# A change to a kernel

A Trainium2 kernel in Tile. Each change is traced through the code before it is run; then its result is given, and at the end why.

## The inputs

From the reference program:

~~~python
D_MODEL = 2048
BATCH = 1
SEQ = 256
DEPTH = 2
CHUNK = 64
Q_BLOCK = 128
NORM_EPS = 1e-6
A_HEADS = 8
A_HEAD_DIM = 128
IDX_HEADS = 16
IDX_DIM = 64
TOPK_MAX = 256
POOL_WINDOWS = (2, 4, 8, 16)
POOL_GROUP = 256
POOL_WIDTH = POOL_GROUP * len(POOL_WINDOWS)
C_HEADS = 8
Q_LORA = 512
KV_LORA = 256
QK_NOPE = 128
QK_ROPE = 64
V_HEAD = 128
ROPE_THETA = 10000.0
LRU_WIDTH = 1024
LRU_BLOCKS = 8
LRU_CONV = 4
LRU_C = 8.0
D_FF = 4096
FFN_CONV = 3
A_WIDTH = A_HEADS * A_HEAD_DIM
AB_IN = 3 * A_WIDTH + IDX_HEADS * IDX_DIM + IDX_DIM + IDX_HEADS + POOL_WIDTH
AB_OUT = A_WIDTH + POOL_WIDTH
CD_IN = Q_LORA + KV_LORA + QK_ROPE + 2 * LRU_WIDTH
CD_OUT = C_HEADS * V_HEAD + LRU_WIDTH
N_EVEN = (DEPTH + 1) // 2
N_ODD = DEPTH // 2
D_MIX = D_MODEL
N_GROUPS = 4
GROUP_W = D_MIX // N_GROUPS
HEAD_DIM = 128
N_HEADS = GROUP_W // HEAD_DIM
DIFF_QK_DIM = HEAD_DIM // 2
MOBA_BLOCK = 256
MOBA_TOPK = 3
MOBA_Q_CHUNK = 64
GLA_DK = HEAD_DIM // 2
GLA_DV = HEAD_DIM
GLA_RANK = 16
def setup_inputs(seed=0):
    out = dict(first_inputs(seed))
    for name, value in second_inputs(seed + 1).items():
        if name != "x":
            out[name + "_2"] = value
    return out
def setup_inputs(seed=0):
    import zlib
    import numpy as np
    out = dict(_drawn_inputs(seed))
    spreads = {}
    factors = {'q_norm_g': 4.454,
     'kv_norm_g': 3.309,
     'lru_ba': 5.176,
     'norm_g_2': 4.965,
     'fox_fb_2': 64.0,
     'diff_lam_2': 8.0,
     'diff_norm_g_2': 8.0,
     'gla_ba_2': 7.293,
     'gla_norm_g_2': 8.0,
     'final_norm_g_2': 7.681}
    for name, (base, spread) in spreads.items():
        noise = np.random.default_rng([zlib.crc32(name.encode()), seed]).standard_normal(out[name].shape)
        drawn = base * np.exp(spread * noise) if base else spread * noise
        out[name] = jnp.asarray(drawn.astype(out[name].dtype))
    for name, factor in factors.items():
        out[name] = (out[name] * factor).astype(out[name].dtype)
    return out
~~~

## The kernel

This version passes the check below. Parts that the changes do not touch are left out, as marked.

~~~python
import math
from contextlib import ExitStack
import numpy as np
import concourse.bass as bass
import concourse.tile as tile
from concourse import mybir
from concourse._compat import with_exitstack
F32 = mybir.dt.float32
F32R = mybir.dt.float32r
I32 = mybir.dt.int32
U8 = mybir.dt.uint8
AF = mybir.ActivationFunctionType
OP = mybir.AluOpType
P = 128
T = 256
DM = 2048
KT = DM // P
DFF = 4096
NEG = -3.0e38
TAKEN = -3.3e38
OFF = -1.0e30
EPS = 1e-6
MAGIC = float(0x5F3759DF)
N_SUB = 899
EVAC = 600
SEG = {}
# ... lines 27 to 31 left out
    SEG[_n] = _o
    _o += _w
PRM = {}
# ... lines 35 to 43 left out
NPRM = _o
CST = {}
# ... lines 46 to 49 left out
NCST = _o
# ... lines 51 to 71 left out
):
    nc = tc.nc
    PS = bass.MemoryType.PSUM
    cp = ctx.enter_context(tc.tile_pool(name="cp", bufs=1))
    ap_ = ctx.enter_context(tc.tile_pool(name="actp", bufs=13))
    rawp = ctx.enter_context(tc.tile_pool(name="rawp", bufs=5))
    hlp = ctx.enter_context(tc.tile_pool(name="hlp", bufs=4))
    wk = ctx.enter_context(tc.tile_pool(name="wk", bufs=8))
    sm = ctx.enter_context(tc.tile_pool(name="sm", bufs=6))
    pp = ctx.enter_context(tc.tile_pool(name="pp", bufs=4, space=PS))
    pa = ctx.enter_context(tc.tile_pool(name="pa", bufs=4, space=PS))
    V, S, G, TE = nc.vector, nc.scalar, nc.gpsimd, nc.tensor
    def a8(dt=F32, shape=None):
        return ap_.tile(shape or [P, 8, T], dt, tag="a8", name="a8")
    def w2(dt=F32, shape=None):
        return wk.tile(shape or [P, 2, T], dt, tag="w2", name="w2")
    def small(n, tag="s8", dt=F32):
        return sm.tile([P, n], dt, tag=tag, name=tag)
    prm_t = cp.tile([P, NPRM], F32, name="prm_t")
    cst_t = cp.tile([P, NCST], F32, name="cst_t")
    x_t = cp.tile([P, KT, T], F32, name="x_t")
    def pc(name, i=0, n=1):
        o, w = PRM[name]
        return prm_t[:, o + i : o + i + n]
    def cc(name):
        o, w = CST[name]
        return cst_t[:, o : o + w]
    raw0 = [rawp.tile([P, 1024], F32, tag="raw", name="raw") for _ in range(5)]
    with tc.high_priority(offset=3000):
# ... lines 101 to 116 left out
    def new_sub():
        with tc.high_priority(offset=3000):
# ... lines 119 to 121 left out
            else:
                r = rawp.tile([P, 1024], F32, tag="raw", name="raw")
                nc.sync.dma_start(r, wpk[n])
            h = hlp.tile([P, 1024], F32R, tag="h", name="h")
            l = hlp.tile([P, 1024], F32R, tag="l", name="l")
            for a in (slice(0, 256), slice(256, 1024)) if n == 0 else (slice(0, 1024),):
                S.activation(out=h[:, a], in_=r[:, a], func=AF.Copy)
                V.tensor_tensor(out=l[:, a], in0=r[:, a], in1=h[:, a].bitcast(F32), op=OP.subtract)
            ws["h"], ws["l"], ws["u"] = h, l, 0
            ws["n"] = n + 1
    def blk(key, units=1):
        if ws["u"] == 8:
            new_sub()
        u = ws["u"]
        assert u + units <= 8
        plan.append((ws["n"] - 1, u, key))
        ws["u"] = u + units
        return ws["h"][:, u * P : (u + units) * P], ws["l"][:, u * P : (u + units) * P]
    def projT(ks, cols, key, xs, evac, hooks={}, hold=False):
        nb = (len(cols) + 1) // 2
        pts = [pp.tile([P, 2, T], F32, tag="pp", name="pp") for _ in range(nb)]
        for i, k in enumerate(ks):
            if i in hooks:
                hooks[i]()
            xh, xl = xs(k)
            for ci, c in enumerate(cols):
                h, l = blk(key(k, c))
                o = pts[ci // 2][:, ci % 2]
                last = i == len(ks) - 1
                TE.matmul(o, h, xh, start=(i == 0 and ci % 2 == 0), stop=False, skip_group_check=True)
                TE.matmul(o, h, xl, start=False, stop=False, skip_group_check=True)
                TE.matmul(o, l, xh, start=False, stop=last, skip_group_check=True)
        def evacs():
            with tc.high_priority(offset=EVAC):
                for b in range(nb):
                    evac(b, pts[b])
        if hold:
            return evacs
        evacs()
    def projV(ks, key, xs, evac):
        pts = [pp.tile([P, 512], F32, tag="pp", name="pp") for _ in range(2)]
        for i, k in enumerate(ks):
            xh, xl = xs(k)
            h, l = blk(key(k), 4)
            last = i == len(ks) - 1
            for q in range(2):
                sl = slice(q * P, q * P + P)
                TE.matmul(pts[q], xh[:, sl], h, start=(i == 0), stop=False, skip_group_check=True)
                TE.matmul(pts[q], xh[:, sl], l, start=False, stop=False, skip_group_check=True)
                TE.matmul(pts[q], xl[:, sl], h, start=False, stop=last, skip_group_check=True)
        with tc.high_priority(offset=EVAC):
            for q in range(2):
                evac(q, pts[q])
    def split(val, hi, lo):
        S.activation(out=hi, in_=val, func=AF.Copy)
        V.tensor_tensor(out=lo, in0=val, in1=hi.bitcast(F32), op=OP.subtract)
    eps_t = cp.tile([P, 1], F32, name="eps_t")
    V.memset(eps_t, 4.0 * EPS)
    def rsqrt(ss, n, width):
        y = small(n, "ny")
        V.tensor_scalar(out=y, in0=ss, scalar1=4.0 / width, scalar2=4.0 * EPS, op0=OP.mult, op1=OP.add)
        p = small(n, "nr")
        S.activation(out=p, in_=ss, func=AF.Sqrt, scale=4.0 / width, bias=eps_t)
        iy = small(n, "ny")
        V.reciprocal(out=iy, in_=y)
        a = small(n, "nr")
        V.reciprocal(out=a, in_=p)
        b = small(n, "nr")
        V.tensor_tensor(out=b, in0=p, in1=iy, op=OP.mult)
        r = sm.tile([P, n], F32, tag="rc", name="rc")
        V.tensor_tensor(out=r, in0=a, in1=b, op=OP.add)
        return r
    def sqrt_ready(after):
        S.activation(out=small(1, "nr"), in_=after, func=AF.Sqrt, scale=0.0, bias=eps_t)
    def col_sums(sqs, ps=None, last=True):
        first = ps is None
        if first:
            ps = pa.tile([P, 2], F32, tag="pa", name="pn")
        for i, a in enumerate(sqs):
            for q in range(2):
                TE.matmul(ps[:, q : q + 1], a[:, q * P : q * P + P], ones[:, 0:1], start=(first and q == 0 and i == 0),
                          stop=(last and i == len(sqs) - 1), skip_group_check=True)
        return ps
    def rstd_sums(sqs, n):
        return rsqrt(col_sums(sqs), 2, n)
    def rstd_rows(r):
        pb = pa.tile([P, T], F32, tag="pa", name="pn")
        for q in range(2):
            dg = sm.tile([P, P], F32, tag="dg", name="dg", bufs=2)
            V.tensor_scalar(out=dg, in0=ident, scalar1=r[:, q : q + 1], scalar2=None, op0=OP.mult)
            TE.matmul(pb[:, q * P : q * P + P], ones, dg, start=(q == 0), stop=True, skip_group_check=True)
        return pb
    def to_sb(pb):
        rb = sm.tile([P, 2, T], F32, tag="rb", name="rb", bufs=3)
        S.activation(out=rb[:, 0], in_=pb, func=AF.Copy)
        S.activation(out=rb[:, 1], in_=pb, func=AF.Copy)
        return rb
    def rstd_sb(sqs, n):
        r = rstd_sums(sqs, n)
        return r, to_sb(rstd_rows(r))
    class XS:
        def __init__(self, gname):
            self.g = gname
            self.h = [a8(F32R) for _ in range(2)]
            self.l = [a8(F32R) for _ in range(2)]
            self.acc = w2()
        def add(self, k, n=2):
            for j in range(k, k + n):
                hi, lo = self.h[j // 8][:, j % 8], self.l[j // 8][:, j % 8]
                S.activation(out=hi, in_=x_t[:, j], func=AF.Copy, scale=pc(self.g, j))
                V.scalar_tensor_tensor(out=lo, in0=x_t[:, j], scalar=pc(self.g, j), in1=hi.bitcast(F32),
                                       op0=OP.mult, op1=OP.subtract)
        def squares(self):
            for k in range(0, KT, 2):
                sq = w2() if k else self.acc
                S.activation(out=sq, in_=x_t[:, k : k + 2], func=AF.Square)
                if k:
                    V.tensor_tensor(out=self.acc, in0=self.acc, in1=sq, op=OP.add)
        def hooks(self, held):
            def sums():
                self.rc = rstd_sums([self.acc[:, 0], self.acc[:, 1]], DM)
            def rows():
                self.rb = to_sb(rstd_rows(self.rc))
            return {3: sums, 7: rows, 9: held}
        def __call__(self, k):
            return self.h[k // 8][:, k % 8], self.l[k // 8][:, k % 8]
    class Post:
        def __init__(self, gname):
            self.g = gname
            self.m = None
        def evac(self, c, ps):
# ... lines 253 to 263 left out
            for j in range(n):
                V.tensor_scalar(out=self.m[(c + j) // 8][:, (c + j) % 8], in0=ps[:, j],
                                scalar1=pc(self.g, c + j), scalar2=None, op0=OP.mult)
        def mid(self):
            self.ps = col_sums([self.acc[:, 0], self.acc[:, 1]], last=False)
        def finish(self, nxt):
            with tc.high_priority(offset=20000):
                pb = rstd_rows(rsqrt(col_sums([self.sq], self.ps), 2, DM))
            rb = sm.tile([P, T], F32, tag="rb1", name="rb1", bufs=1)
# ... lines 273 to 284 left out
            nxt.squares()
    def out_proj(key, korder, xs, evac, wide=6, mid=None):
        if wide:
            projT(korder, list(range(wide)), key, xs, lambda b, ps: evac(2 * b, ps))
        for c in list(range(wide, 14, 2)) + [14, 15]:
            projT(korder, [c, c + 1] if c < 14 else [c], key, xs, lambda b, ps, c=c: evac(c, ps),
                  {len(korder) // 2: mid} if mid and c == 15 else {})
    QS = (slice(0, P), slice(P, 3 * P))
    def smax(ps, mask, scale, norm=True):
        t = w2(shape=[P, 3 * P])
        mn = small(2)
# ... lines 296 to 303 left out
        V.reciprocal(out=ri, in_=rs)
# ... lines 305 to 308 left out
    def pipeline(n, first, second, depth=2):
        held = []
        for i in range(n):
            held.append(first(i))
            if i >= depth:
                second(i - depth, held[i - depth])
        for i in range(max(n - depth, 0), n):
            second(i, held[i])
    def p_trans(p, dst):
        ps = pa.tile([P, 3 * P], F32, tag="pa", name="pa")
        for i in range(3):
            TE.transpose(ps[:, i * P : i * P + P], p[:, i * P : i * P + P], ident)
        V.tensor_copy(dst, ps)
    def av_T(pt, v0, v1, o, start):
        TE.matmul(o, v0, pt[:, 0 : 2 * P], start=start, stop=False, skip_group_check=True)
        TE.matmul(o[:, P : 2 * P], v1, pt[:, 2 * P : 3 * P], start=False, stop=True, skip_group_check=True)
    def ev_mul(dst, xsn):
        def f(b, ps):
            V.tensor_tensor(out=dst[:, 2 * b : 2 * b + 2], in0=ps, in1=xsn.rb, op=OP.mult)
        return f
    def mixer0(xs, post):
        W = lambda k, c: ("ab_w_in", 0, k * P, ((c, P),))
        KS = range(KT)
        qi = a8()
        eq = lambda b, ps: ev_mul(qi, xs)(b, ps)
        held = projT(KS, [3072 + P * j for j in range(6)], W, xs, eq, hold=True)
# ... lines 335 to 338 left out
        misc = w2()
        wiT = sm.tile([P, 2, 16], F32, tag="wi", name="wi", bufs=1)
        def ev_misc(b, ps):
            V.tensor_tensor(out=kid[0:64, 0], in0=ps[0:64, 0], in1=xs.rb[0:64, 0], op=OP.mult)
            V.tensor_tensor(out=misc[:, 0], in0=ps[:, 0], in1=xs.rb[:, 0], op=OP.mult)
            nc.sync.dma_start(kid[64:128, 0], kid[0:64, 0])
            pt = pa.tile([P, 2, P], F32, tag="pa", name="pa")
            for q in range(2):
                TE.transpose(pt[:, q], misc[:, 0, q * P : q * P + P], ident)
            V.tensor_scalar(out=wiT, in0=pt[:, :, 64:80], scalar1=1.0 / 32.0, scalar2=None, op0=OP.mult)
# ... lines 349 to 351 left out
        def index_scores(q):
            nk = P * (q + 1)
            acc = sc[:, QS[q]]
            for g in range(4):
                pts = [pa.tile([P, 2, T], F32, tag="pa", name="pa") for _ in range(2)]
# ... lines 357 to 387 left out
        def scores(h):
            ps = pa.tile([P, 3 * P], F32, tag="pa", name="pa")
            TE.matmul(ps[:, QS[0]], qT[:, h, 0:P], kT[:, h, 0:P], start=True, stop=True, skip_group_check=True)
            TE.matmul(ps[:, QS[1]], qT[:, h, P:T], kT[:, h, :], start=False, stop=True, skip_group_check=True)
            return smax(ps, mb, 128.0 ** -0.5)[0]
# ... lines 393 to 416 left out
        mh, ml = [a8(F32R) for _ in range(2)], [a8(F32R) for _ in range(2)]
# ... lines 418 to 423 left out
            def ev_pool(b, ps, g=g):
                t = w2()
                for j in range(2):
                    V.tensor_scalar(out=t[:, j], in0=ps[:, j], scalar1=pc("pool_b", 2 * g + j),
                                    scalar2=pc("pool_s", 2 * g + j), op0=OP.add, op1=OP.mult)
                split(t, mh[1][:, 2 * g : 2 * g + 2], ml[1][:, 2 * g : 2 * g + 2])
            projT(range(2), [0, 1], lambda k, c, g=g: ("pool_w", 0, g * 256 + k * P, ((c * P, P),)),
                  lambda k, g=g: (ph[:, 2 * g + k], pl[:, 2 * g + k]), ev_pool)
        for h in range(0, 8, 2):
            o = pa.tile([P, 2, T], F32, tag="pa", name="pa")
# ... lines 434 to 459 left out
        key = lambda k, c: ("ffn_up", l, k * P, ((c * P, P),))
        gc = lambda j0, n: [c for j in range(j0, j0 + n) for c in (j, j + 32)]
        held = projT(range(KT), gc(0, 3), key, xs, unit, hold=True)
# ... lines 463 to 467 left out
    def mixer1(xs, post):
        KS = range(KT)
# ... lines 470 to 474 left out
        xch, xcl = a8(F32R), a8(F32R)
        def rec_input(j, hooks={}):
            projT(KS, [832 + P * j, 832 + P * j + P], lambda k, c: ("cd_w_in", 0, k * P, ((c, P),)), xs,
                  lambda b, ps: ev_mul(xr, xs)(j // 2, ps), hooks)
        def rec_conv(j):
            for n in (j, j + 1):
                S.activation(out=xc[:, n], in_=xr[:, n], func=AF.Identity, scale=pc("lcw", 24 + n), bias=pc("lcb", n))
                for d in (1, 2, 3):
                    V.scalar_tensor_tensor(out=xc[:, n, d:], in0=xr[:, n, : T - d], scalar=pc("lcw", 8 * (3 - d) + n),
                                           in1=xc[:, n, d:], op0=OP.mult, op1=OP.add)
            split(xc[:, j : j + 2], xch[:, j : j + 2], xcl[:, j : j + 2])
        held = projT(KS, list(range(6)), kz, xs, lambda b, ps: ev_mul(z, xs)(b, ps), hold=True)
# ... lines 487 to 491 left out
        _, rqb = rstd_sb([sqs[i][:, j] for i in range(2) for j in range(2)], 512)
# ... lines 493 to 507 left out
        V.tensor_scalar(out=ang[:, 0], in0=ang[:, 1], scalar1=cc("freq"), scalar2=None, op0=OP.mult)
        C1, C2_ = 6.28125, float(np.float32(2 * math.pi - 6.28125))
        C3 = float(2 * math.pi - 6.28125 - np.float64(np.float32(2 * math.pi - 6.28125)))
        BIG = 12582912.0
        for i, ph_ in ((0, 0.25), (1, 0.0)):
            n = rt[:, i]
            V.tensor_scalar(out=n, in0=ang[:, 0], scalar1=1.0 / (2 * math.pi), scalar2=ph_, op0=OP.mult, op1=OP.add)
            V.tensor_scalar(out=n, in0=n, scalar1=BIG, scalar2=None, op0=OP.add)
            V.tensor_scalar(out=n, in0=n, scalar1=BIG, scalar2=None, op0=OP.subtract)
            a = tab[:, i]
            V.scalar_tensor_tensor(out=a, in0=n, scalar=-C1, in1=ang[:, 0], op0=OP.mult, op1=OP.add)
            V.scalar_tensor_tensor(out=a, in0=n, scalar=-C2_, in1=a, op0=OP.mult, op1=OP.add)
            V.scalar_tensor_tensor(out=a, in0=n, scalar=-C3, in1=a, op0=OP.mult, op1=OP.add)
            if i == 0:
                V.tensor_scalar(out=a, in0=a, scalar1=math.pi / 2, scalar2=None, op0=OP.add)
            V.tensor_scalar(out=a, in0=a, scalar1=3.1415925, scalar2=-3.1415925, op0=OP.min, op1=OP.max)
            S.activation(out=a, in_=a, func=AF.Sin)
        V.tensor_scalar(out=tab[:, 1], in0=tab[:, 1], scalar1=cc("sgn"), scalar2=None, op0=OP.mult)
        rec_input(6)
        rec_conv(4)
        kr = w2()
        projT(KS, [6], kz, xs, lambda b, ps: V.tensor_tensor(out=kr[:, 0], in0=ps[:, 0], in1=xs.rb[:, 0], op=OP.mult))
        rec_conv(6)
        xq = lambda k: (ch[:, k], cl[:, k])
        xk = lambda k: (ch[:, 4 + k], cl[:, 4 + k])
        qn, kn = a8(), a8()
        qrs = a8()
        qr, qsw = qrs[:, 0:4], qrs[:, 4:8]
        kq = lambda k, c: ("w_q_up", 0, k * P, c)
        for h in range(0, 8, 2):
            projT(range(4), [((h * 192, P),), ((h * 192 + 192, P),)], kq, xq,
                  lambda b, ps, h=h: V.tensor_tensor(out=qn[:, h : h + 2], in0=ps, in1=rqb, op=OP.mult))
        for i in range(0, 4, 2):
            projT(range(4), [((384 * j + 128, 64), (384 * j + 320, 64)) for j in (i, i + 1)], kq, xq,
                  lambda b, ps, i=i: V.tensor_tensor(out=qr[:, i : i + 2], in0=ps, in1=rqb, op=OP.mult))
        nc.sync.dma_start(kr[64:128, 0], kr[0:64, 0])
        for a, b in ((0, 32), (32, 0), (64, 96), (96, 64)):
            nc.sync.dma_start(kr[a : a + 32, 1], kr[b % 64 : b % 64 + 32, 0])
            nc.sync.dma_start(qsw[a : a + 32], qr[b : b + 32])
        for v, w, n in ((kr[:, 0:1], kr[:, 1:2], 1), (qr, qsw, 4)):
            V.tensor_tensor(out=v, in0=v, in1=tab[:, 0:1].to_broadcast([P, n, T]), op=OP.mult)
            V.tensor_tensor(out=w, in0=w, in1=tab[:, 1:2].to_broadcast([P, n, T]), op=OP.mult)
            V.tensor_tensor(out=v, in0=v, in1=w, op=OP.add)
        kk = lambda k, c: ("w_kv_up", 0, k * P, c)
        for h in range(0, 8, 2):
            projT(range(2), [((h * 256, P),), ((h * 256 + 256, P),)], kk, xk,
                  lambda b, ps, h=h: V.tensor_tensor(out=kn[:, h : h + 2], in0=ps, in1=rkb, op=OP.mult))
        vt = a8(shape=[P, 2, 1024])
        for n in range(2):
            projV(range(2), lambda k, n=n: ("w_kv_up", 0, k * P, tuple((h * 256 + P, P) for h in range(4 * n, 4 * n + 4))),
                  xk, lambda q, ps, n=n: S.activation(out=vt[:, q, 512 * n : 512 * n + 512], in_=ps, func=AF.Copy,
                                                      scale=rkc[:, q : q + 1]))
        lam = pc("llam", 0, 8)
        sp = sm.tile([P, 4, 8], F32, tag="sp", name="sp", bufs=1)
        V.scalar_tensor_tensor(out=sp[:, 0], in0=lam, scalar=-1.0, in1=lam, op0=OP.mult, op1=OP.max)
        S.activation(out=sp[:, 0], in_=sp[:, 0], func=AF.Exp, scale=-1.0)
        V.tensor_scalar(out=sp[:, 1], in0=sp[:, 0], scalar1=2.0, scalar2=None, op0=OP.add)
        V.reciprocal(out=sp[:, 1], in_=sp[:, 1])
        V.tensor_tensor(out=sp[:, 0], in0=sp[:, 0], in1=sp[:, 1], op=OP.mult)
        V.tensor_tensor(out=sp[:, 1], in0=sp[:, 0], in1=sp[:, 0], op=OP.mult)
# ... lines 568 to 571 left out
        V.tensor_tensor(out=sp[:, 2], in0=sp[:, 2], in1=sp[:, 0], op=OP.mult)
        V.tensor_scalar(out=sp[:, 3], in0=lam, scalar1=-1.0, scalar2=0.0, op0=OP.mult, op1=OP.max)
        V.tensor_tensor(out=sp[:, 3], in0=sp[:, 3], in1=sp[:, 2], op=OP.add)
        V.tensor_scalar(out=sp[:, 2], in0=sp[:, 3], scalar1=8.0, scalar2=None, op0=OP.mult)
        V.tensor_scalar(out=sp[:, 3], in0=sp[:, 3], scalar1=-8.0, scalar2=None, op0=OP.mult)
        gr = a8()
        gi = a8()
        for n in range(8):
            def ev_g(b, ps, n=n):
                S.activation(out=gr[:, n], in_=ps[:, 0], func=AF.Sigmoid, bias=pc("lba", n))
                S.activation(out=gi[:, n], in_=ps[:, 1], func=AF.Sigmoid, bias=pc("lbx", n))
            projT([n], ["lru_wa", "lru_wx"], lambda k, c: (c, 0, k * P, ((0, P),)),
                  lambda k: (xch[:, k], xcl[:, k]), ev_g)
        mh, ml = [a8(F32R), None], [a8(F32R), None]
        ob = {}
        def scores(hh):
            r = slice(64 * (hh % 2), 64 * (hh % 2) + 64)
            ps = pa.tile([P, 3 * P], F32, tag="pa", name="pa")
            for q in range(2):
                sl, nk = slice(q * P, q * P + P), P * (q + 1)
                TE.matmul(ps[:, QS[q]], qn[:, hh, sl], kn[:, hh, 0:nk], start=(q == 0), stop=False,
                          skip_group_check=True)
                TE.matmul(ps[:, QS[q]], qr[r, hh // 2, sl], kr[r, 0, 0:nk], start=False, stop=True,
                          skip_group_check=True)
            return smax(ps, cc("chunk"), 192.0 ** -0.5)[0]
        def values(hh, p):
            pt = w2(shape=[P, 3 * P])
            p_trans(p, pt)
            if hh % 2 == 0:
                ob[0] = pa.tile([P, 2, T], F32, tag="pa", name="pa")
            av_T(pt, vt[:, 0, hh * P : hh * P + P], vt[:, 1, hh * P : hh * P + P], ob[0][:, hh % 2], hh % 2 == 0)
            if hh % 2:
                split(ob[0], mh[0][:, hh - 1 : hh + 1], ml[0][:, hh - 1 : hh + 1])
        pipeline(8, scores, values)
        gy = a8()
        def y_gate(j):
            def ev_y(b, ps):
                t = w2()
                V.tensor_tensor(out=t, in0=ps, in1=xs.rb, op=OP.mult)
                S.activation(out=gy[:, j : j + 2], in_=t, func=AF.Gelu_apprx_tanh)
            projT(KS, [1856 + P * j, 1856 + P * j + P], lambda k, c: ("cd_w_in", 0, k * P, ((c, P),)), xs, ev_y)
        y_gate(0)
        y_gate(2)
        mh[1], ml[1] = a8(F32R), a8(F32R)
# ... lines 616 to 644 left out
    def hybrid(l, xs, consts, nxt, mid=None):
        cA, cE = consts
        KS = range(KT)
        WI = "w_in_2"
        def c2(name):
            o, w = C2[name]
            return cA[:, o : o + w]
        key = lambda k, c: (WI, l, k * P, ((c, P),))
# ... lines 653 to 656 left out
        gq, gk, misc = w2(), w2(), w2()
        G0 = [((SEG["gla_q"] + P * j, P),) for j in range(2)] + [((SEG["gla_k"] + P * j, P),) for j in range(2)]
        f = SEG["fox_f"]
        G0.append(((f, 4), ("z", 28), (f, 4), ("z", 28), (SEG["gla_a"], 16), ("z", 48)))
        def ev0(b, ps):
            if b == 0:
                for j in range(2):
                    V.scalar_tensor_tensor(out=gq[:, j], in0=ps[:, j], scalar=0.125, in1=xs.rb[:, j],
                                           op0=OP.mult, op1=OP.mult)
            elif b == 1:
                V.tensor_tensor(out=gk, in0=ps, in1=xs.rb, op=OP.mult)
            else:
                V.tensor_tensor(out=misc[:, 0], in0=ps[:, 0], in1=xs.rb[:, 0], op=OP.mult)
        held = projT(KS, list(range(5)), lambda k, c: (WI, l, k * P, G0[c]), xs, ev0, hold=True)
        qkt = [a8()]
        def qk_proj(nm, o, hooks={}):
            qk = qkt[-1]
            c = SEG[nm] + P * (o % 4)
            projT(KS, [c, c + P], key, xs, lambda b, ps: ev_mul(qk, xs)(o // 2, ps), hooks)
        qk_proj("fox_q", 0, xs.hooks(held))
        def logsig(zt, shp):
            t = w2(shape=shp)
            V.scalar_tensor_tensor(out=t, in0=zt, scalar=-1.0, in1=zt, op0=OP.mult, op1=OP.max)
            S.activation(out=t, in_=t, func=AF.Exp, scale=-1.0)
            S.activation(out=t, in_=t, func=AF.Ln, bias=1.0)
            V.scalar_tensor_tensor(out=zt, in0=zt, scalar=0.0, in1=t, op0=OP.min, op1=OP.subtract)
        zf = w2(shape=[64, T])
        V.tensor_scalar(out=zf, in0=misc[0:64, 0], scalar1=pc(f"ffb{l}")[0:64], scalar2=None, op0=OP.add)
        logsig(zf, [64, T])
        cf = w2(shape=[64, T])
        V.tensor_tensor_scan(out=cf, data0=ones[0:64, 0:1].to_broadcast([64, T]), data1=zf, initial=0.0,
                             op0=OP.mult, op1=OP.add)
        rs_ = float(np.float32(128.0 ** 0.5))
# ... lines 690 to 693 left out
        def value(name):
            vt = w4 = a8(shape=[P, 2, 512])
            projV(KS, lambda k: (WI, l, k * P, ((SEG[name], 512),)), xs,
                  lambda q, ps: S.activation(out=vt[:, q], in_=ps, func=AF.Copy, scale=xs.rc[:, q : q + 1]))
            return vt
        oT = [a8(), a8()]
        def norm_trans(ob, n2, g, dst):
            ss = small(4)
            for i in range(2):
                for q in range(2):
                    t = w2(shape=[P, P])
                    S.activation(out=t, in_=ob[:, i, q], func=AF.Square, accum_out=ss[:, 2 * i + q : 2 * i + q + 1])
            r = rsqrt(ss, 4, 128)
            on = w2(shape=[P, 4, P])
            for i in range(2):
                for q in range(2):
                    V.tensor_scalar(out=on[:, 2 * i + q], in0=ob[:, i, q], scalar1=r[:, 2 * i + q : 2 * i + q + 1],
                                    scalar2=None, op0=OP.mult)
            ps = pa.tile([P, 2, T], F32, tag="pa", name="pa")
            for i in range(2):
                for q in range(2):
                    TE.transpose(ps[:, i, q * P : q * P + P], on[:, 2 * i + q], ident)
            V.tensor_scalar(out=dst, in0=ps, scalar1=g, scalar2=None, op0=OP.mult)
        gv = value("gla_v")
        aux1, aux2 = a8(shape=[P, 2048]), a8(shape=[P, 2048])
        gacc = [aux1[:, 512 * i : 512 * i + 512].rearrange("p (a t) -> p a t", a=4) for i in range(2)]
        qe = aux1[:, 1024:1536].rearrange("p (a t) -> p a t", a=2)
        st = aux2[:, 0:768].rearrange("p (c a t) -> p c a t", c=3, a=2)
        wa = aux2[:, 768:1024].rearrange("p (a t) -> p a t", a=2)
        nc.sync.dma_start(wa[64:96], wa2[l])
        pz = pa.tile([P, 2, T], F32, tag="pa", name="pa")
        for j in range(2):
            TE.matmul(pz[:, j], wa[64:96, j], misc[64:96, 0], start=(j == 0), stop=True, skip_group_check=True)
        zt = w2()
        for j in range(2):
            V.tensor_scalar(out=zt[:, j], in0=pz[:, j], scalar1=pc(f"gba{l}", j), scalar2=None, op0=OP.add)
        logsig(zt, [P, 2, T])
        cum = w2()
        for j in range(2):
            for c in range(0, T, 64):
                V.tensor_tensor_scan(out=cum[:, j, c : c + 64], data0=ones[:, 0:1].to_broadcast([P, 64]),
                                     data1=zt[:, j, c : c + 64], initial=0.0, op0=OP.mult, op1=OP.add)
        IT = 1.0 / 16.0
        for i in range(2):
            G.memset(gacc[i], 0.0)
        def gla_level(lv, qf, kf, later=-250):
            mk = c2("mask")[:, lv * 32 : lv * 32 + 32].bitcast(U8)
            pts = [pa.tile([P, 4, P], F32, tag="pa", name="pa") for _ in range(2)]
            for h in range(4):
                e, j = h % 2, h // 2
                r = slice(64 * e, 64 * e + 64)
                for q in range(2):
                    sl = slice(q * P, q * P + P)
                    with tc.high_priority(offset=later):
                        TE.matmul(pts[e][:, 2 * j + q], kf[r, j, sl], qf[r, j, sl], start=(j == 0 and q == 0),
                                  stop=True, skip_group_check=True)
            for e in range(2):
                V.copy_predicated(out=gacc[e], mask=mk.unsqueeze(1).to_broadcast([P, 4, P]), data=pts[e])
        gla_level(0, gq, gk)
        for lv, h in enumerate((1, 2, 4, 8, 16, 32)):
            E_ = w2()
# ... lines 755 to 766 left out
        S.activation(out=ec, in_=cum, func=AF.Exp, scale=IT)
        V.tensor_tensor(out=qe, in0=gq, in1=ec, op=OP.mult)
        kd = w2()
        c4 = cum.rearrange("p a (c t) -> p (a c) t", t=64)
        V.tensor_tensor(out=kd.rearrange("p a (c t) -> p (a c) t", t=64), in0=c4[:, :, 63:64].to_broadcast([P, 8, 64]),
                        in1=c4, op=OP.subtract)
        S.activation(out=kd, in_=kd, func=AF.Exp, scale=IT)
        V.tensor_tensor(out=kd, in0=kd, in1=gk, op=OP.mult)
        kps = pa.tile([P, 2, T], F32, tag="pa", name="pa")
# ... lines 776 to 781 left out
        el = sm.tile([P, 2, 4], F32, tag="el", name="el", bufs=1)
        V.tensor_copy(el, ec4[:, :, :, 63])
        for c in range(3):
            rows = slice(64 * (c % 2), 64 * (c % 2) + 64)
            q = c // 2
            sp_ = pa.tile([P, 2, P], F32, tag="pa", name="pa")
# ... lines 788 to 797 left out
        for e in range(2):
            ob = pa.tile([P, 2, 2, P], F32, tag="pa", name="pa")
# ... lines 800 to 815 left out
        V.tensor_tensor(out=lp[:, 0], in0=lt[:, 0], in1=lt[:, 1], op=OP.mult)
        V.tensor_tensor(out=lp[:, 1], in0=lt[:, 2], in1=lt[:, 3], op=OP.mult)
        ls = small(2)
        V.tensor_reduce(out=ls, in_=lp, op=OP.add, axis=mybir.AxisListType.X)
        S.activation(out=ls, in_=ls, func=AF.Exp)
        lam = sm.tile([P, 2], F32, tag="lam", name="lam", bufs=1)
        V.scalar_tensor_tensor(out=lam[:, 0:1], in0=ls[:, 0:1], scalar=lam0, in1=ls[:, 1:2], op0=OP.add, op1=OP.subtract)
        V.tensor_scalar(out=lam[:, 1:2], in0=pc(f"dng{l}"), scalar1=1.0 - lam0, scalar2=None, op0=OP.mult)
        dq = a8()
        for i, nm in enumerate(("diff_q", "diff_k")):
# ... lines 826 to 840 left out
        def dscores(h):
            pr = []
            for e in range(2):
                r = slice(64 * e, 64 * e + 64)
                ps = pa.tile([P, 3 * P], F32, tag="pa", name="pa")
# ... lines 846 to 852 left out
            for q in range(2):
                V.tensor_scalar(out=p2[:, QS[q]], in0=p2[:, QS[q]], scalar1=lr[:, q : q + 1], scalar2=None, op0=OP.mult)
                V.scalar_tensor_tensor(out=p1[:, QS[q]], in0=p1[:, QS[q]], scalar=r1[:, q : q + 1], in1=p2[:, QS[q]],
                                       op0=OP.mult, op1=OP.subtract)
            return p1
        def dvalues(h, p1):
            i = h % 2
            if i == 0:
                ob[0] = pa.tile([P, 2, 2, P], F32, tag="pa", name="pa")
            o = ob[0]
            pt = w2(shape=[P, 3 * P])
            p_trans(p1, pt)
            hv = slice(h * P, h * P + P)
            TE.matmul(o[:, i, 0], pt[:, 0:P], dv[:, 0, hv], start=(i == 0), stop=True, skip_group_check=True)
            TE.matmul(o[:, i, 1], pt[:, P : 2 * P], dv[:, 0, hv], start=False, stop=False, skip_group_check=True)
            TE.matmul(o[:, i, 1], pt[:, 2 * P : 3 * P], dv[:, 1, hv], start=False, stop=True, skip_group_check=True)
            if i:
                norm_trans(o, 128, lam[:, 1:2], oT[0][:, 3 + h : 5 + h])
        pipeline(4, dscores, dvalues, depth=1)
        for kind, slot in (("fox", 0), ("moba", 1)):
            if kind == "moba":
                qkt.append(a8())
                qk_proj("moba_q", 0)
            qk_proj(kind + "_q", 2)
            qk_proj(kind + "_k", 4)
            qk_proj(kind + "_k", 6)
            qk = qkt[-1]
            if kind == "moba":
                sw = a8()
                for a, b in ((0, 16), (16, 0)):
                    nc.sync.dma_start(sw[a : a + 16], qk[b : b + 16])
                rM = c2("ropeM").rearrange("p (a t) -> p a t", a=2)
                for i in (4, 0):
                    s8 = slice(i, i + 4)
                    V.tensor_tensor(out=qk[0:32, s8], in0=qk[0:32, s8], in1=rM[0:32, 0:1].to_broadcast([32, 4, T]), op=OP.mult)
                    V.tensor_tensor(out=sw[0:32, s8], in0=sw[0:32, s8], in1=rM[0:32, 1:2].to_broadcast([32, 4, T]), op=OP.mult)
                    V.tensor_tensor(out=qk[0:32, s8], in0=qk[0:32, s8], in1=sw[0:32, s8], op=OP.add)
            vt = value(kind + "_v")
            def fscores(h, qk=qk, kind=kind):
                ps = pa.tile([P, 3 * P], F32, tag="pa", name="pa")
                for q in range(2):
                    sl, nk = slice(q * P, q * P + P), P * (q + 1)
                    TE.matmul(ps[:, QS[q]], qk[:, h, sl], qk[:, 4 + h, 0:nk], start=(q == 0), stop=(kind == "moba"),
                              skip_group_check=True)
                    if kind == "fox":
                        TE.matmul(ps[:, QS[q]], Am[0:64, h, sl], Bm[0:64, h, 0:nk], start=False, stop=True,
                                  skip_group_check=True)
                return smax(ps, causal, 128.0 ** -0.5)[0]
            def fvalues(h, p, vt=vt, slot=slot):
                pt = w2(shape=[P, 3 * P])
                p_trans(p, pt)
                if h % 2 == 0:
                    ob[0] = pa.tile([P, 2, T], F32, tag="pa", name="pa")
                av_T(pt, vt[:, 0, h * P : h * P + P], vt[:, 1, h * P : h * P + P], ob[0][:, h % 2], h % 2 == 0)
                if h % 2:
                    V.tensor_copy(oT[slot][:, h - 1 : h + 1], ob[0])
            pipeline(4, fscores, fvalues)
        mh, ml = [a8(F32R) for _ in range(2)], [a8(F32R) for _ in range(2)]
        for i, nm in enumerate(("fox_g", "diff_g", "moba_g", "gla_g")):
            for j in range(0, 4, 2):
                hs = (j, j + 1) if nm != "gla_g" else (j // 2, j // 2 + 2)
                k0 = 4 * i + j
                def ev_gate(b, ps, k0=k0):
                    t = w2()
                    V.tensor_tensor(out=t, in0=ps, in1=xs.rb, op=OP.mult)
                    t2 = w2()
                    S.activation(out=t2, in_=t, func=AF.Silu)
                    e = slice(k0 % 8, k0 % 8 + 2)
                    V.tensor_tensor(out=t, in0=t2, in1=oT[k0 // 8][:, e], op=OP.mult)
                    split(t, mh[k0 // 8][:, e], ml[k0 // 8][:, e])
                projT(KS, [SEG[nm] + P * h for h in hs], key, xs, ev_gate)
        krow = list(range(12)) + [12, 14, 13, 15]
        ko = lambda k, c: ("w_out_2", l, krow[k] * P, ((c * P, P),))
        def ev_out(c, ps):
            n = 1 if c >= 14 else 2
            V.tensor_tensor(out=x_t[:, c : c + n], in0=x_t[:, c : c + n], in1=ps[:, 0:n], op=OP.add)
            nxt(c, n)
        sqrt_ready(ml[1][:, 7, 0:1].bitcast(F32))
        out_proj(ko, list(range(KT)), lambda k: (mh[k // 8][:, k % 8], ml[k // 8][:, k % 8]), ev_out, mid=mid)
    def dump():
        nc.sync.dma_start(out, x_t)
    class Last:
        def __init__(self):
            self.acc = w2()
            self.y = [a8() for _ in range(2)]
        def add(self, k, n):
            with tc.high_priority(offset=20000 if k == KT - 1 else 0):
                sq = w2() if k else self.acc
                S.activation(out=sq[:, 0:n], in_=x_t[:, k : k + n], func=AF.Square)
                if k == KT - 1:
                    self.sq = sq[:, 0]
                elif k:
                    V.tensor_tensor(out=self.acc[:, 0:n], in0=self.acc[:, 0:n], in1=sq[:, 0:n], op=OP.add)
            for j in range(k, k + n):
                S.activation(out=self.y[j // 8][:, j % 8], in_=x_t[:, j], func=AF.Copy, scale=pc("final", j))
        def mid(self):
            self.ps = col_sums([self.acc[:, 0], self.acc[:, 1]], last=False)
        def finish(self):
            rb = rstd_rows(rsqrt(col_sums([self.sq], self.ps), 2, DM))
            for k, n in ((0, 1), (1, 3), (4, 4), (8, 4), (12, 2), (14, 2)):
                y = self.y[k // 8][:, k % 8 : k % 8 + n]
                V.tensor_tensor(out=y, in0=y, in1=rb.unsqueeze(1).to_broadcast([P, n, T]), op=OP.mult)
                nc.sync.dma_start(out[:, k : k + n], y)
    def chain():
        xs = XS("mix_pre0")
# ... lines 958 to 990 left out
    def put(name, a):
        o, w = CST[name]
        cst[:, o : o + w] = a
# ... lines 994 to 1004 left out
    def put2(name, a):
        o, w = C2[name]
        cst2[0, :, o : o + w] = a
    causal = np.where(s <= q, 0.0, OFF)
    put2("causal", np.concatenate([causal[:P, :P], causal[P:, :]], axis=1))
    def rope(rot, period):
        half = rot // 2
        inv = (500000.0 ** (-np.arange(0, rot, 2) / rot)).astype(np.float32)
        ang = (np.arange(T, dtype=np.float32)[None, :] * inv[:, None]).astype(np.float64)
        tab = np.zeros((P, 2, T))
        tab[:, 0] = 1.0
        for b in range(0, P, period):
            tab[b : b + half, 0] = np.cos(ang)
            tab[b + half : b + rot, 0] = np.cos(ang)
            tab[b : b + half, 1] = -np.sin(ang)
            tab[b + half : b + rot, 1] = np.sin(ang)
        return tab.reshape(P, 2 * T)
# ... lines 1022 to 1030 left out
        same = (a // (2 * h)) == (b // (2 * h))
# ... lines 1032 to 1036 left out
    def put(name, a):
        o, w = PRM[name]
        a = np.asarray(a, dtype=np.float32).reshape(w, P).T
        prm[:, o : o + w] = a
# ... lines 1041 to 1094 left out
_SHAPES = {
# ... lines 1096 to 1098 left out
def kernel(**inputs):
# ... lines 1100 to 1102 left out
    args = [nc.dram_tensor(f"in_{n}_dram", s, dt, kind="ExternalInput").ap() for n, (s, dt) in _SHAPES.items()]
    args.append(nc.dram_tensor("out_0_dram", (P, KT, T), F32, kind="ExternalOutput").ap())
# ... lines 1105 to 1112 left out
~~~

## The check

Each version is built for the chip and then run in the instruction-level simulator with its race detector on. The run must end, and the outputs must be finite and agree with the reference within bounds. A version can fail by a data race, a semaphore race, a deadlock, NaN or inf, wrong values, a read of memory that it has not written, or a refusal by the build. The simulator fills memory that was never written with NaN and refuses most reads of bytes that still belong to an earlier tile. Tile gives a tile its slot at its first write; tiles of one tag take their slots in the order in which the code first writes them, while other ready work may be reordered; a deadlock over slots is found when the kernel is built.

## Change 1, to the kernel above

~~~diff
--- before.py
+++ after.py
@@ -144,13 +144,19 @@
             if i in hooks:
                 hooks[i]()
             xh, xl = xs(k)
+            last = i == len(ks) - 1
+            cs = []
             for ci, c in enumerate(cols):
                 h, l = blk(key(k, c))
                 o = pts[ci // 2][:, ci % 2]
-                last = i == len(ks) - 1
                 TE.matmul(o, h, xh, start=(i == 0 and ci % 2 == 0), stop=False, skip_group_check=True)
-                TE.matmul(o, h, xl, start=False, stop=False, skip_group_check=True)
-                TE.matmul(o, l, xh, start=False, stop=last, skip_group_check=True)
+                TE.matmul(o, l, xh, start=False, stop=False, skip_group_check=True)
+                cs.append((o, h))
+                if len(cols) <= 2:
+                    TE.matmul(o, h, xl, start=False, stop=last, skip_group_check=True)
+            if len(cols) > 2:
+                for o, h in cs:
+                    TE.matmul(o, h, xl, start=False, stop=last, skip_group_check=True)
         def evacs():
             with tc.high_priority(offset=EVAC):
                 for b in range(nb):
@@ -548,6 +554,15 @@
             V.tensor_tensor(out=v, in0=v, in1=tab[:, 0:1].to_broadcast([P, n, T]), op=OP.mult)
             V.tensor_tensor(out=w, in0=w, in1=tab[:, 1:2].to_broadcast([P, n, T]), op=OP.mult)
             V.tensor_tensor(out=v, in0=v, in1=w, op=OP.add)
+        gr, gi = a8(), a8()
+        def rec_gate(n):
+            def ev_g(b, ps):
+                S.activation(out=gr[:, n], in_=ps[:, 0], func=AF.Sigmoid, bias=pc("lba", n))
+                S.activation(out=gi[:, n], in_=ps[:, 1], func=AF.Sigmoid, bias=pc("lbx", n))
+            projT([n], ["lru_wa", "lru_wx"], lambda k, c: (c, 0, k * P, ((0, P),)),
+                  lambda k: (xch[:, k], xcl[:, k]), ev_g)
+        for n in range(4):
+            rec_gate(n)
         kk = lambda k, c: ("w_kv_up", 0, k * P, c)
         for h in range(0, 8, 2):
             projT(range(2), [((h * 256, P),), ((h * 256 + 256, P),)], kk, xk,
@@ -574,14 +589,8 @@
         V.tensor_tensor(out=sp[:, 3], in0=sp[:, 3], in1=sp[:, 2], op=OP.add)
         V.tensor_scalar(out=sp[:, 2], in0=sp[:, 3], scalar1=8.0, scalar2=None, op0=OP.mult)
         V.tensor_scalar(out=sp[:, 3], in0=sp[:, 3], scalar1=-8.0, scalar2=None, op0=OP.mult)
-        gr = a8()
-        gi = a8()
-        for n in range(8):
-            def ev_g(b, ps, n=n):
-                S.activation(out=gr[:, n], in_=ps[:, 0], func=AF.Sigmoid, bias=pc("lba", n))
-                S.activation(out=gi[:, n], in_=ps[:, 1], func=AF.Sigmoid, bias=pc("lbx", n))
-            projT([n], ["lru_wa", "lru_wx"], lambda k, c: (c, 0, k * P, ((0, P),)),
-                  lambda k: (xch[:, k], xcl[:, k]), ev_g)
+        for n in range(4, 8):
+            rec_gate(n)
         mh, ml = [a8(F32R), None], [a8(F32R), None]
         ob = {}
         def scores(hh):
@@ -674,15 +683,26 @@
             c = SEG[nm] + P * (o % 4)
             projT(KS, [c, c + P], key, xs, lambda b, ps: ev_mul(qk, xs)(o // 2, ps), hooks)
         qk_proj("fox_q", 0, xs.hooks(held))
-        def logsig(zt, shp):
-            t = w2(shape=shp)
-            V.scalar_tensor_tensor(out=t, in0=zt, scalar=-1.0, in1=zt, op0=OP.mult, op1=OP.max)
-            S.activation(out=t, in_=t, func=AF.Exp, scale=-1.0)
-            S.activation(out=t, in_=t, func=AF.Ln, bias=1.0)
-            V.scalar_tensor_tensor(out=zt, in0=zt, scalar=0.0, in1=t, op0=OP.min, op1=OP.subtract)
+        aux1, aux2 = a8(shape=[P, 2048]), a8(shape=[P, 2048])
+        wa = aux2[:, 768:1024].rearrange("p (a t) -> p a t", a=2)
+        nc.sync.dma_start(wa[64:96], wa2[l])
+        pz = pa.tile([P, 2, T], F32, tag="pa", name="pa")
+        for j in range(2):
+            TE.matmul(pz[:, j], wa[64:96, j], misc[64:96, 0], start=(j == 0), stop=True, skip_group_check=True)
+        zt = w2()
+        for j in range(2):
+            V.tensor_scalar(out=zt[:, j], in0=pz[:, j], scalar1=pc(f"gba{l}", j), scalar2=None, op0=OP.add)
         zf = w2(shape=[64, T])
         V.tensor_scalar(out=zf, in0=misc[0:64, 0], scalar1=pc(f"ffb{l}")[0:64], scalar2=None, op0=OP.add)
-        logsig(zf, [64, T])
+        zs = [(zf, w2(shape=[64, T])), (zt, w2())]
+        for z, t in zs:
+            V.scalar_tensor_tensor(out=t, in0=z, scalar=-1.0, in1=z, op0=OP.mult, op1=OP.max)
+        for z, t in zs:
+            S.activation(out=t, in_=t, func=AF.Exp, scale=-1.0)
+        for z, t in zs:
+            S.activation(out=t, in_=t, func=AF.Ln, bias=1.0)
+        for z, t in zs:
+            V.scalar_tensor_tensor(out=z, in0=z, scalar=0.0, in1=t, op0=OP.min, op1=OP.subtract)
         cf = w2(shape=[64, T])
         V.tensor_tensor_scan(out=cf, data0=ones[0:64, 0:1].to_broadcast([64, T]), data1=zf, initial=0.0,
                              op0=OP.mult, op1=OP.add)
@@ -715,19 +735,9 @@
                     TE.transpose(ps[:, i, q * P : q * P + P], on[:, 2 * i + q], ident)
             V.tensor_scalar(out=dst, in0=ps, scalar1=g, scalar2=None, op0=OP.mult)
         gv = value("gla_v")
-        aux1, aux2 = a8(shape=[P, 2048]), a8(shape=[P, 2048])
         gacc = [aux1[:, 512 * i : 512 * i + 512].rearrange("p (a t) -> p a t", a=4) for i in range(2)]
         qe = aux1[:, 1024:1536].rearrange("p (a t) -> p a t", a=2)
         st = aux2[:, 0:768].rearrange("p (c a t) -> p c a t", c=3, a=2)
-        wa = aux2[:, 768:1024].rearrange("p (a t) -> p a t", a=2)
-        nc.sync.dma_start(wa[64:96], wa2[l])
-        pz = pa.tile([P, 2, T], F32, tag="pa", name="pa")
-        for j in range(2):
-            TE.matmul(pz[:, j], wa[64:96, j], misc[64:96, 0], start=(j == 0), stop=True, skip_group_check=True)
-        zt = w2()
-        for j in range(2):
-            V.tensor_scalar(out=zt[:, j], in0=pz[:, j], scalar1=pc(f"gba{l}", j), scalar2=None, op0=OP.add)
-        logsig(zt, [P, 2, T])
         cum = w2()
         for j in range(2):
             for c in range(0, T, 64):
@@ -868,12 +878,24 @@
             TE.matmul(o[:, i, 1], pt[:, 2 * P : 3 * P], dv[:, 1, hv], start=False, stop=True, skip_group_check=True)
             if i:
                 norm_trans(o, 128, lam[:, 1:2], oT[0][:, 3 + h : 5 + h])
+        qk_proj("fox_q", 2)
         pipeline(4, dscores, dvalues, depth=1)
+        mh, ml = [a8(F32R) for _ in range(2)], [a8(F32R) for _ in range(2)]
+        def gate(nm, j):
+            hs = (j, j + 1) if nm != "gla_g" else (j // 2, j // 2 + 2)
+            k0 = 4 * ("fox_g", "diff_g", "moba_g", "gla_g").index(nm) + j
+            def ev_gate(b, ps):
+                t = w2()
+                V.tensor_tensor(out=t, in0=ps, in1=xs.rb, op=OP.mult)
+                t2 = w2()
+                S.activation(out=t2, in_=t, func=AF.Silu)
+                e = slice(k0 % 8, k0 % 8 + 2)
+                V.tensor_tensor(out=t, in0=t2, in1=oT[k0 // 8][:, e], op=OP.mult)
+                split(t, mh[k0 // 8][:, e], ml[k0 // 8][:, e])
+            projT(KS, [SEG[nm] + P * h for h in hs], key, xs, ev_gate)
         for kind, slot in (("fox", 0), ("moba", 1)):
             if kind == "moba":
-                qkt.append(a8())
-                qk_proj("moba_q", 0)
-            qk_proj(kind + "_q", 2)
+                qk_proj("moba_q", 2)
             qk_proj(kind + "_k", 4)
             qk_proj(kind + "_k", 6)
             qk = qkt[-1]
@@ -906,21 +928,16 @@
                 av_T(pt, vt[:, 0, h * P : h * P + P], vt[:, 1, h * P : h * P + P], ob[0][:, h % 2], h % 2 == 0)
                 if h % 2:
                     V.tensor_copy(oT[slot][:, h - 1 : h + 1], ob[0])
+            if kind == "fox":
+                qkt.append(a8())
+                qk_proj("moba_q", 0)
+            else:
+                gate("fox_g", 0)
+                gate("fox_g", 2)
             pipeline(4, fscores, fvalues)
-        mh, ml = [a8(F32R) for _ in range(2)], [a8(F32R) for _ in range(2)]
-        for i, nm in enumerate(("fox_g", "diff_g", "moba_g", "gla_g")):
+        for nm in ("diff_g", "gla_g", "moba_g"):
             for j in range(0, 4, 2):
-                hs = (j, j + 1) if nm != "gla_g" else (j // 2, j // 2 + 2)
-                k0 = 4 * i + j
-                def ev_gate(b, ps, k0=k0):
-                    t = w2()
-                    V.tensor_tensor(out=t, in0=ps, in1=xs.rb, op=OP.mult)
-                    t2 = w2()
-                    S.activation(out=t2, in_=t, func=AF.Silu)
-                    e = slice(k0 % 8, k0 % 8 + 2)
-                    V.tensor_tensor(out=t, in0=t2, in1=oT[k0 // 8][:, e], op=OP.mult)
-                    split(t, mh[k0 // 8][:, e], ml[k0 // 8][:, e])
-                projT(KS, [SEG[nm] + P * h for h in hs], key, xs, ev_gate)
+                gate(nm, j)
         krow = list(range(12)) + [12, 14, 13, 15]
         ko = lambda k, c: ("w_out_2", l, krow[k] * P, ((c * P, P),))
         def ev_out(c, ps):
@@ -928,7 +945,7 @@
             V.tensor_tensor(out=x_t[:, c : c + n], in0=x_t[:, c : c + n], in1=ps[:, 0:n], op=OP.add)
             nxt(c, n)
         sqrt_ready(ml[1][:, 7, 0:1].bitcast(F32))
-        out_proj(ko, list(range(KT)), lambda k: (mh[k // 8][:, k % 8], ml[k // 8][:, k % 8]), ev_out, mid=mid)
+        out_proj(ko, list(range(8)) + list(range(12, 16)) + list(range(8, 12)), lambda k: (mh[k // 8][:, k % 8], ml[k // 8][:, k % 8]), ev_out, mid=mid)
     def dump():
         nc.sync.dma_start(out, x_t)
     class Last:
~~~

### Trace

1. The diff in order.
- `projT`: the `l·xh` product moves before `h·xl`. With more than two columns, the `h·xl` products of a k are deferred to after all columns. Touches `pp` banks and the `h`/`l` tags.
- `mixer1`: `gr, gi` (tag `a8`) and gates 0 to 3 move ahead of the `w_kv_up` projections; gates 4 to 7 stay.
- `hybrid`: `aux1`, `aux2`, `wa`, `pz`, `zt` move ahead of `value("gla_v")`; the two log-sigmoids are interleaved (tags `a8`, `pa`, `w2`).
- `hybrid`: `fox_q` 2 moves before the diff pipeline, `moba_q` 0 before the fox pipeline, `fox_g` gates before the moba pipeline; `mh`, `ml` are created earlier (tag `a8`).
- `out_proj`: k order becomes 0..7, 12..15, 8..11.

2. Does the new matmul order break accumulation? A bank holds columns ci and ci+1. The `start` matmul is `h·xh` of the even ci at i=0, the first issued in that bank, so it clears the bits once. Column ci+1 then finds its bits clear and overwrites; all later products add. By the Trainium skill's PSUM page, matmuls complete in program order. The deferred `h·xl` comes after both columns have been started, so it adds. For i=15 `last` sits on `h·xl`, the final product of each column; setting it has no effect on the chip. Closed.

3. Do deferred `h` views outlive their slots? `cols` is 6 at the widest printed call; 6 blocks out of 8 per sub span at most two subs, so two `h` tiles out of 4. Nothing between waits for their release. Closed.

4. Does the weight order still match? `blk` appends to `plan` as the code runs, so packing follows the new order, as far as the printed part shows (`_pack_weights` is left out). Gates 0 to 3 take 4·2 = 8 units, one whole sub. The moved `qk_proj` and `gate` calls take 32 units, four subs. So the 4-unit `projV` blocks keep their alignment and the assert holds.

5. `mixer1`: are operands of the early gates written? `xch`, `xcl` are filled for all 8 chunks by `rec_conv(6)`, emitted before `kr`'s users. `lba`, `lbx` are parameters. `rec_gate(n)` binds n as an argument. Data is fine.

6. `mixer1`: does tag `a8`, with `bufs=13`, still fit? Live tiles at the first write of `kn` (evacuation of the kk loop, h=0), after the new gates have written `gr` and `gi`:
- `xs.h`, `xs.l`: 4, read later by `y_gate`.
- `ch`, `cl`: 2. They are indexed to `4 + k` with k up to 1, so six chunks of T, too wide for a `w2` or `h` tile; read by `xk` in kk and `projV`.
- `xch`, `xcl`: 2, read by gates 4 to 7 after `vt`.
- `qn`, `qrs`: 2, read by `scores`.
- `gr`, `gi`: 2, with chunks 4 to 7 still to be written.

That is 12. `xc` has eight chunks, hence the same size; its later reads fall in left-out lines 616 to 644. It is the convolution's result and the natural input that `gi` must gate; with it the count is 13.

7. Is `xc` really live? Compare the passing code. At `vt` it held xs 4, `ch`, `cl`, `xch`, `xcl`, `qn`, `qrs`, `kn`, `vt`, that is 12, or 13 with `xc`. At `mh[0]`, `ml[0]` it held xs 4, `qn`, `kn`, `qrs`, `vt`, `gr`, `gi`, `mh[0]`, `ml[0]`, again 12, or 13 with `xc`. Both points fill exactly 13 with `xc` live, so the count agrees with the constant. The later use is not printed, so this remains the one inferred part.

8. Follow the 14th tile. `kn` needs a slot at the evacuation of kk h=0. Which of the 13 can be released without it?
- `ch`, `cl`: after `projV`'s matmuls. The four kk calls each take one `pp` tile (two columns, nb=1), and each one's release needs its evacuation into `kn`. Four tiles fill `pp` with `bufs=4`. `projV` then needs two more `pp` tiles and cannot start.
- `xch`, `xcl`, `gr`, `gi`: need gates 4 to 7, whose `pp` tiles are first written after `projV`'s.
- xs: needs `y_gate`, later still in `pp`.
- `qn`, `qrs`: need `scores`, which reads `kn`.
- `xc`: a recurrence reading it needs `gi` chunks 4 to 7.

Each release waits on `kn`. This is a cycle over slots, found when the kernel is built.

9. What if `xc` were already free? Then `kn` is 13th and `vt` 14th. `vt`'s first write waits, but `projV` n=1 can take the two remaining `pp` tiles, finish its matmuls and free `ch`, `cl`. So the cycle rests on `xc`.

10. `hybrid` early `aux2`: `wa[64:96]` is written by DMA before `pz` reads it; `misc[64:96]` is written by `ev0` through hook 9 of `qk_proj("fox_q", 0, ...)`, emitted before. `w2` holds gq, gk, misc, zt, zf and two t's, 7 of 8, and the t's die before `cf` is needed. Closed.

11. `hybrid` gates: `fox_g` reads `oT[0][:, 0:4]`, written by the fox pipeline one trip earlier. `a8` there: xs 4, `oT` 2, moba `qk`, `sw`, `vt`, `mh[0]`, `ml[0]`, 11 besides the constants `cA` and `cE`. The closures bind `qk`, `vt`, `slot` by default arguments, so appending to `qkt` before the fox pipeline leaves fox scores on the old tile.

12. `out_proj` order: `krow[k]` and `mh[k // 8]` use the same k, so only the summation order changes. `sqrt_ready` reads `ml[1][:, 7]`, written by the `gla_g` gate. Closed.

13. Weighing: matmul order, hybrid moves and output order hold up. The place that decides is `gr, gi = a8(), a8()` ahead of `kn`: it adds two live tiles where the passing code already came to 12, or 13 with `xc`. With `xc` live the slots and the four `pp` tiles lock each other on every schedule. The forecast is a deadlock found at build, with the residual doubt in the unprinted reads of `xc`.

Verdict before the run: it deadlocks (chance of passing: 17 in 100).

### Result

The version deadlocked.

~~~text
DeadlockException: Deadlock detected!
Tile a8_11671 (needed by I-11937, InstTensorTensor from kernel.py::569) is waiting for a slot of tag 'a8' (without tag= or offset=, a tile's tag is its name) of pool 'actp' (bufs=13); all of that tag's slots are held by a8_10468, a8_10469, a8_10470, a8_10471, a8_10580, a8_10581, a8_10582, a8_11162, a8_11163, a8_11670, a8_11672, a8_11880, a8_11881.
Tile pp_11993 (needed by I-11995, InstMatmult from kernel.py::175) is waiting for a slot of tag 'pp' (without tag= or offset=, a tile's tag is its name) of pool 'pp' (bufs=4); all of that tag's slots are held by pp_11924, pp_11938, pp_11958, pp_11972.
Tile h_12330 (needed by I-12332, InstActivation from kernel.py::128) is waiting for a slot of tag 'h' (without tag= or offset=, a tile's tag is its name) of pool 'hlp' (bufs=4); all of that tag's slots are held by h_11975, h_12003, h_12025, h_12087.
Tile raw_12482 (needed by I-12483, InstDMACopy from kernel.py::124) is waiting for a slot of tag 'raw' (without tag= or offset=, a tile's tag is its name) of pool 'rawp' (bufs=5); all of that tag's slots are held by raw_12328, raw_12358, raw_12388, raw_12418, raw_12452.
If the tiles on a line above must be live at the same time, raise bufs= for their tag or give some of them another tag.
  line 1123, in kernel: with tile.TileContext(nc) as tc:
~~~

## Trying a fix

Steps 6 to 8 found this cycle: `a8_11671` is `kn`, refused with 13 holders, `gr` and `gi` among them; `pp_11993` is `projV`'s, behind four kk banks. Early gate results need a place outside tag `a8` until `ch` and `cl` free slots.

~~~diff
--- before.py
+++ after.py
@@ -556,8 +556,16 @@
             V.tensor_tensor(out=v, in0=v, in1=w, op=OP.add)
         gr, gi = a8(), a8()
+        pre = []
+        def gate_sig(n, src):
+            S.activation(out=gr[:, n], in_=src[:, 0], func=AF.Sigmoid, bias=pc("lba", n))
+            S.activation(out=gi[:, n], in_=src[:, 1], func=AF.Sigmoid, bias=pc("lbx", n))
         def rec_gate(n):
             def ev_g(b, ps):
-                S.activation(out=gr[:, n], in_=ps[:, 0], func=AF.Sigmoid, bias=pc("lba", n))
-                S.activation(out=gi[:, n], in_=ps[:, 1], func=AF.Sigmoid, bias=pc("lbx", n))
+                if n < 4:
+                    t = w2()
+                    V.tensor_copy(t, ps)
+                    pre.append(t)
+                else:
+                    gate_sig(n, ps)
             projT([n], ["lru_wa", "lru_wx"], lambda k, c: (c, 0, k * P, ((0, P),)),
                   lambda k: (xch[:, k], xcl[:, k]), ev_g)
@@ -590,4 +598,6 @@
         V.tensor_scalar(out=sp[:, 2], in0=sp[:, 3], scalar1=8.0, scalar2=None, op0=OP.mult)
         V.tensor_scalar(out=sp[:, 3], in0=sp[:, 3], scalar1=-8.0, scalar2=None, op0=OP.mult)
+        for n, t in enumerate(pre):
+            gate_sig(n, t)
         for n in range(4, 8):
             rec_gate(n)
~~~

The early gate matmuls stay early, but their sums wait in four `w2` tiles. `gr` and `gi` are first written after `vt`, so `kn` and `vt` are the 12th and 13th `a8` tiles, and `projV` then frees `ch` and `cl`. With `kr`, five `w2` slots of 8 are held; the rotary tiles leave without the gates. The remaining risk is an unprinted long-lived `w2` tile, or a second slot fault in `hybrid` that the first one hid. Chance of passing: 82 in 100.

The patched version passed the check.

The run confirms that the cycle is gone and that nothing it hid fails the check; the patched version was not run on a chip. The patch cures the fault. It gives up part of the change: the sigmoids of gates 0 to 3 run after `vt`, behind four added copies into `w2`. The forecast's 12th and 13th places count `xc`, whose later reads are left out, so they are likely.

## Why change 1 failed

The rule is Tile's slot order: tiles of one tag are first written in the order in which the code writes them, and a cycle over slots stops the build. In the first kernel `gr` and `gi` were first written after `projV`, when `ch` and `cl` could be released, so `kn` and `vt` never waited for a gate.

On a chip. The build stops while the instructions are being ordered, so no program exists and nothing reaches a chip.

The trace in hindsight. Steps 6 and 8 decided it, and both hold: 4 + 2 + 2 + 2 + 2 is 12, 13 with `xc`, and four kk evacuations fill `pp` in front of `projV`. The doubt of steps 7 and 13 is settled in number, since 13 slots were held; that the 13th is `xc` stays likely, because the message does not name variables. Step 9's branch with `xc` free was not run. The patched version keeps the `projT`, `hybrid` and `out_proj` changes of steps 2 and 10 to 12, and the check accepted them together.

To carry over. When tiles of a tag are first written earlier, count the tag's live tiles at each later first write, and where they fill the tag, check whether some holder can be released without anything that waits for that write. Moving only half of the readers of `xch` and `xcl`, as with gates 0 to 3 here, releases neither tile, so the early results need spare slots, in this tag or in another.
